# A change to a kernel

A Trainium2 kernel in raw Bass. Each change is traced through the code before it is run; then its result is given, and at the end why.

## The inputs

From the reference program:

~~~python
D_MODEL = 1024
BATCH = 1
SEQ = 256
DEPTH = 2
D_MIX = D_MODEL
D_FF = 2816
NSA_HEADS = 8
NSA_KV_GROUPS = 2
NSA_HEAD_DIM = 64
NSA_GROUP_SIZE = NSA_HEADS // NSA_KV_GROUPS
NSA_OUT = NSA_HEADS * NSA_HEAD_DIM
NSA_KV_DIM = NSA_KV_GROUPS * NSA_HEAD_DIM
CMP_BLOCK = 32
CMP_STRIDE = 16
SLC_BLOCK = 64
SLC_TOPK = 8
WINDOW = 512
Q_BLOCK = 128
POOL_WINDOWS = (2, 4, 8, 16)
POOL_GROUPS = 4
POOL_GROUP_DIM = 64
POOL_DIM = POOL_GROUPS * POOL_GROUP_DIM
GLA_HEADS = 4
GLA_KEY_DIM = 32
GLA_VAL_DIM = 64
GLA_GATE_RANK = 16
GLA_TAU = 16.0
GLA_CHUNK = 64
GLA_QK = GLA_HEADS * GLA_KEY_DIM
GLA_OUT = GLA_HEADS * GLA_VAL_DIM
IN_SPLITS = (NSA_OUT, NSA_KV_DIM, NSA_KV_DIM, NSA_KV_DIM, NSA_KV_DIM, NSA_KV_DIM, NSA_KV_DIM,
             3 * NSA_HEADS, POOL_DIM, GLA_QK, GLA_QK, GLA_OUT, GLA_GATE_RANK, GLA_OUT)
D_IN = NSA_OUT + 6 * NSA_KV_DIM + 3 * NSA_HEADS + POOL_DIM + 2 * GLA_QK + 2 * GLA_OUT + GLA_GATE_RANK
ALPHA = (2.0 * DEPTH) ** 0.25
LN_EPS = 1e-5
def setup_inputs(seed=0):
    out = dict(first_inputs(seed))
    for name, value in second_inputs(seed + 1).items():
        if name != "x":
            out[name + "_2"] = value
    return out
def setup_inputs(seed=0):
    import zlib
    import numpy as np
    out = dict(_drawn_inputs(seed))
    spreads = {}
    factors = {'cmp_pe': 3.684,
     'gla_ba': 3.363,
     'gla_norm_g': 3.501,
     'ada_b_2': 2.834,
     'ln_mix_b_2': 3.331,
     'ln_ffn_g_2': 8.388,
     'ln_ffn_b_2': 9.415,
     'mlstm_conv_b_2': 4.379,
     'mlstm_norm_w_2': 35.122,
     'mlstm_skip_2': 42.294,
     's5_lambda_re_2': 64.0,
     's5_lambda_im_2': 54.36,
     's5_b_re_2': 47.824,
     's5_b_im_2': 63.448,
     's5_c_re_2': 63.232,
     's5_c_im_2': 49.792,
     's5_log_dt_2': 40.752,
     's5_b_glu_2': 23.86,
     'ln_mix_g_2': 3.007}
    for name, (base, spread) in spreads.items():
        noise = np.random.default_rng([zlib.crc32(name.encode()), seed]).standard_normal(out[name].shape)
        drawn = base * np.exp(spread * noise) if base else spread * noise
        out[name] = __import__('jax').numpy.asarray(drawn.astype(out[name].dtype))
    for name, factor in factors.items():
        out[name] = (out[name] * factor).astype(out[name].dtype)
    return out
~~~

## The kernel

This version passes the check below. Parts that the changes do not touch are left out, as marked.

~~~python
from contextlib import ExitStack
import numpy as np
import concourse.bass as bass
from concourse import mybir
F32 = mybir.dt.float32
F32R = mybir.dt.float32r
U32 = mybir.dt.uint32
ALU = mybir.AluOpType
ACT = mybir.ActivationFunctionType
AX_X = mybir.AxisListType.X
P = 128
SEQ = 256
NT = SEQ // P
D = 1024
KD = D // P
# ... lines 16 to 48 left out
def shape_constants():
# ... lines 50 to 83 left out
    for name, a in parts.items():
        a = np.asarray(a, np.float32)
        at[name] = (start, a.shape[1])
        cols.append(a)
# ... lines 88 to 97 left out
class Events:
    def __init__(self, sem, names):
        self.sem, self.names = sem, list(names)
        self.at = {n: i + 1 for i, n in enumerate(self.names)}
        assert len(self.at) == len(self.names)
        self.made = 0
    def inc(self, name, rep=0):
        assert self.at[name] + rep * len(self.names) == self.made + 1, (name, self.names[self.made % len(self.names)])
        self.made += 1
        return self.sem, 1
    def after(self, name, rep=0):
        return self.sem, rep * len(self.names) + self.at[name]
class Panel:
    def __init__(self, slot, landed, over, before):
        self.slot, self.landed, self.over, self.before = slot, landed, over, before
class Ring:
# ... lines 114 to 116 left out
    def take(self, slot=None, dmas=1, over=None):
# ... lines 118 to 124 left out
        before, self.over[slot] = self.over[slot], [over, over]
        return Panel(slot, self.landed[slot][0], over, [b for i, b in enumerate(before) if b is not None and b not in before[:i]])
    def take_place(self, place, over):
        slot, at = divmod(place, 2)
        self.landed[slot][at] += 16
        before, self.over[slot][at] = self.over[slot][at], over
# ... lines 131 to 133 left out
        self.place, self.landed, self.before = place, landed, before
# ... lines 135 to 153 left out
def program(nc, A, out, const_at, stages, ctx):
    def sb(name, shape, dt=F32):
        return ctx.enter_context(nc.sbuf_tensor(name, shape, dt))
    def sem(name):
        return ctx.enter_context(nc.semaphore(name))
    psum = ctx.enter_context(nc.psum_tensor("psum", [P, 8, 512], F32))
# ... lines 160 to 267 left out
    mixA = Events(sem("mix_act"), ["ga", "gaT", "abs", "ex", "ln1", "eb", "enb", "ekd", "sr", "q0", "q1", "kdT", "kskw", "vs", "vw",
# ... lines 269 to 274 left out
    outH = Events(sem("mix_out_high"), [f"w{i}" for i in range(4)])
    outL = Events(sem("mix_out_low"), [f"w{i}" for i in range(4)])
    mixedL = Events(sem("mix_mixed_low"), ["pool2", "oC", "oT0", "oT1"])
    mixG = Events(sem("mix_pool"), ["zeros", "sr"])
    eight = range(8)
    turned = [f"{t}{i}" for t in range(NT) for i in range(4)]
    mlP = Events(sem("ml_pe"), [f"in{j}" for j in range(9)] + ["reps"] + [f"in{j}" for j in range(9, 16)] +
                 ["gates", "v0", "v1", "gsel"] + [f"v{j}" for j in range(2, 8)] + ["F"] + [f"q{j}" for j in six] +
                 ["abc", "q6", "q7", "S0", "S1", "T0", "T1"] + [f"n{j}" for j in eight] + [f"h{i}" for i in turned] +
                 ["wo0", "wo1", "wo2"])
    mlA = Events(sem("ml_act"), ["xh0", "up0", "xh1", "xh2", "up1"] + [n for j in eight for n in (f"up{j + 2}", f"in{j}")] +
                 [n for j in range(8, 16) for n in (f"up{j + 2}", f"in{j}", f"xc{j - 8}") if n not in ("up16", "up17")] +
                 ["parts", "abs", "ex", "ln1", "wh00", "wh01"] + [f"q{j}" for j in eight] +
                 ["E0", "E1", "em", "wh10", "wh11", "T0", "T1", "skip0", "hstd0", "skip1", "skip2", "skip3"] +
                 [f"yh0{i}" for i in range(4)] + ["hstd1", "wh20"] + [f"yh1{i}" for i in range(4)] +
                 ["wh21", "wh30", "wh31"])
    mlV = Events(sem("ml_dve"), ["xl0", "lo0", "xl1", "xl2", "lo1"] +
                 [n for j in eight for n in (f"lo{j + 2}", f"conv{j}", "spread") if n != "spread" or j == 6] +
                 ["lo10", "gate_fold", "lo11", "qk_fold", "lo12", "bd_v"] + [f"lo{j}" for j in range(13, 16)] + ["bd_q", "v0", "v1", "v2", "gts"] +
                 [f"v{j}" for j in range(3, 8)] +
                 ["logf", "diag", "wl00", "wl01", "am0", "am1", "m0", "m1", "sd0", "wl10", "wl11", "sd1", "mv0", "hn0",
                  "hs00", "hs01", "hs02", "hs03", "yl00", "yl01", "mv1", "hn1", "hs10", "hs11", "yl02", "yl03",
                  "hs12", "hs13", "yl10", "yl11", "wl20", "wl21", "wl30", "wl31", "yl12", "yl13"])
# ... lines 298 to 308 stand in the diff
                names.append(f"kb{k - 1}")
            if odd:
                names.append(f"ct{k}")
            elif k >= 2:
                names.append(f"y{k - 2}")
        return names + [f"y{KD - 1}"]
    def s5_act_order():
        names = ["phase1", "bt4", "bt5"]
        for k in range(KD):
            if 0 < k and k + 1 < KD:
                names.append(f"phase{k + 1}")
# ... lines 320 to 340 stand in the diff
    s5A = Events(sem("s5_act"), ["dt", "mag", "abs", "cos", "mag2", "phase0", "abs0", "rot0"] + [f"bt{i}" for i in range(4)] + s5_act_order() +
                 ["bias", "up0", "up1", "up2", "gelu1", "xh1", "up3", "sig00", "sig01"] +
                 [f"up{i}" for i in range(4, 8)] + ["sig10", "sig11"])
    s5V = Events(sem("s5_dve"), ["lam_dt", "turn", "b_wide", "b_next", "angle0"] + s5_dve_order())
    s5G = Events(sem("s5_pool"), ["ct_clear", "two_rows"] + [n for k in range(KD) for n in (f"x{2 * k}", f"x{2 * k + 1}", f"c{k}")])
    rg = Ring(ring_freed)
    PN = {}
    def plan_ffn(key):
        base = FFN_HALVES * (5 if key == "moe" else key)
        for i in range(FFN_HALVES):
            PN[key, i] = rg.take_place(PLACE_OF[i], (halves_used, base + i + 1))
        PN[key, "upper"] = [rg.take(slot, dmas=0, over=(halves_used, base + FFN_HALVES)) for slot in (3, TAIL)]
        rg.next = 2
    STRIDE = {}
    for st in stages:
        if st.startswith("ffn"):
            plan_ffn(int(st[3:]))
        elif st.startswith("mix"):
            l = int(st[3:])
            PN["mix", l, "upper"] = rg.take(TAIL, dmas=0, over=(acc_done, 1 + l))
            for i in range(len(IN_PANELS)):
                if i == 3:
                    PN["mix", l, "w1"] = rg.take(3, dmas=4, over=mixP.after("cmp0", l))
# ... lines 364 to 377 left out
        elif st == "s5":
            for name in "sx":
                PN["s5", "scratch_" + name] = rg.take(dmas=0, over=s5P.after("y7") if name == "x" else s5G.after(f"x{S5_UNITS - 1}"))
# ... lines 381 to 394 left out
    def landed_half(pn, e=None):
        slot, at = divmod(pn.place, 2)
        n = pn.landed if e is None else e * STRIDE["landed"][slot][at] + pn.landed
        return (ring_landed, half_landed)[at][slot], n
    def place(pn, of=None):
        slot, at = divmod(pn.place, 2)
        return (ring if of is None else of)[:, slot, at * HALF:(at + 1) * HALF]
    def panel(pn, k, w, first=0):
        return slot_of(pn)[:, first:first + k * w].rearrange("p (k w) -> p k w", w=w)
# ... lines 404 to 459 left out
    def second_params_sp(sp):
        def load(dst, src):
            load_param(sp, second_params_landed, NSECOND, dst, src)
        for i, name in enumerate(("mlstm_wq_2", "mlstm_wk_2", "mlstm_wv_2")):
# ... lines 464 to 467 left out
    def columns_act(act):
        act.wait_ge(param_cols, 4)
        act.copy(cols_a[:, :], psum[:, 0, 0:120]).then_inc(param_ready, 1)
        act.copy(cols_b[:, :], psum[:, 1, 0:110]).then_inc(param_ready, 1)
        act.copy(lam[:, :], psum[:, 2, 0:96]).then_inc(param_ready, 1)
        act.copy(pe_col[:, :, :], psum[:, 3, 0:4 * CMP_BLOCK].rearrange("p (v j) -> p v j", v=4)).then_inc(param_ready, 1)
# ... lines 474 to 485 left out
    def columns_dve(dve):
        dve.wait_ge(params_landed, NPARAM[0])
        dve.tensor_copy(lam_nat[64:96, :].rearrange("s (g p) -> s g p", g=2),
                        dt_nat[64:96, :].unsqueeze(2).to_broadcast([32, 2, S5_P])).then_inc(param_rows, 1)
    def start_pe(pe):
        pe.wait_ge(consts_landed, 16)
        for _ in range(8):
            pe.matmul(psum[:, 4, 0:P], ident, ident, start=True, stop=True)
# ... lines 494 to 496 left out
    def columns_pe(pe):
        pe.wait_ge(params_landed, NPARAM[0])
        pe.wait_ge(param_rows, 2)
        pe.transpose(psum[:, 0, 0:120], cols_a_nat[0:120, :], ident[0:120, 0:120]).then_inc(param_cols, 1)
        pe.transpose(psum[:, 1, 0:110], cols_b_nat[0:110, :], ident[0:110, 0:110]).then_inc(param_cols, 1)
        pe.transpose(psum[:, 2, 0:96], lam_nat[:, :], ident[0:96, 0:96]).then_inc(param_cols, 1)
        for v in range(4):
            last = pe.transpose(psum[:, 3, v * CMP_BLOCK:(v + 1) * CMP_BLOCK],
                                pe_nat[:, v, :, :].rearrange("j a d -> j (a d)"), ident[0:CMP_BLOCK, 0:CMP_BLOCK])
        last.then_inc(param_cols, 1)
    def turn_x(pe, q, t):
# ... lines 508 to 510 left out
        for b in range(2):
# ... lines 512 to 515 left out
            for k in range(4):
                last = pe.transpose(psum[:, 2 * t + b, k * P:(k + 1) * P],
                                    x[:, t, (4 * b + k) * P:(4 * b + k + 1) * P], ident)
            last.then_inc(x_turned, 1)
    def copy_xT_act(act, q, t):
        for b in range(2):
# ... lines 522 to 525 left out
            act.copy(dst, psum[:, i, :].rearrange("p (k n) -> p k n", k=4)).then_inc(xT_ready, 1)
    def modulate(eng, q, i):
        l, w = divmod(q - 6, 2)
        t, b = divmod(i, 2)
        eng.wait_ge(x_turned, 4 * q + i + 1)
        for k in range(4):
            dst, src = xT[:, 4 * b + k, t * P:(t + 1) * P], psum[:, i, k * P:(k + 1) * P]
# ... lines 533 to 544 left out
    def split_xT_dve(dve, q, t):
        for b in range(2):
# ... lines 547 to 549 left out
            dve.tensor_tensor(xT_r[:, part[0], part[1]], psum[:, i, :].rearrange("p (k n) -> p k n", k=4),
# ... lines 551 to 555 left out
        part = slice(t * P, (t + 1) * P)
        dve.wait_ge(xh_ready, NT * n + t + 1)
        dve.tensor_tensor(xT_r[:, :, part], xT[:, :, part], xh[:, t, :, :], ALU.subtract).then_inc(xl_ready, 2)
    def keep_busy(pe, at, times):
        for _ in range(times):
            pe.matmul(psum[:, at, :], ones, const("bands")[:, 0:512], start=True, stop=True)
# ... lines 562 to 580 left out
    def ln_dve(dve, step, m, source, ready, between=None, measured=None, own=None):
# ... lines 582 to 624 left out
        def scale_halves(t):
# ... lines 626 to 629 left out
            for i, signal in enumerate((x_columns, x_ready)):
# ... lines 631 to 667 left out
    def acc(t, half=None):
        if half is None:
            return psum[:, 4 + 2 * t:6 + 2 * t, :].rearrange("p b n -> p (b n)")
        return psum[:, 4 + 2 * t + half, :]
# ... lines 672 to 706 left out
    class Pass:
        def __init__(self, key, tiles=NT, e=None):
# ... lines 709 to 713 left out
            self.first = key * NG if e is None else e * (NC * tiles) + 5 * NG
# ... lines 715 to 723 left out
        def banks(self, c, t):
            b = 2 * self.tiles * ((c + 1) % 2) + 2 * t
            return psum[:, b, :], psum[:, b + 1, :]
        def groups(self, c):
            return self.first + self.tiles * (c + 1)
        def before(self, g, lag=2):
            v = self.first + (g - lag + 1)
            return v if not isinstance(v, int) or v > 0 else None
    def half_of(i):
        if i < UP_HALVES:
            c, j = divmod(i, 4)
# ... lines 735 to 763 left out
    def ffn_pe(pe, r):
# ... lines 765 to 806 left out
        def opening():
# ... lines 808 to 810 left out
            for i in range(3):
                ups.append(upper[i].rearrange("p (k n) -> p k n", n=w))
                lows.append(place(PN[key, i], ring_r).rearrange("p (k n) -> p k n", n=w))
            def products(i, t, x_part, w_parts, start=False, stop=False):
                dst = r.banks(0, t)[i // 2][:, 0:w]
                pairs = [(k, w_) for k in range(4) for w_ in w_parts]
                for n, (k, w_) in enumerate(pairs):
# ... lines 818 to 922 left out
        def turn(c):
            for t in range(tiles):
                g = tiles * c + t
                pe.wait_ge(h_ready, r.first + (g + 1))
# ... lines 927 to 993 left out
        before = PN[r.key, "upper"][i // 2].before if r.e is None and i < UPPERS else []
# ... lines 995 to 1010 left out
    def ffn_act(act, r):
# ... lines 1012 to 1022 left out
        def copy_h(c):
            nf = CHUNKS[c][1] // P
            for t in range(tiles):
                act.wait_ge(h_turned, r.first + (tiles * c + t + 1))
# ... lines 1027 to 1062 left out
    def ffn_dve(dve, step, r):
        tiles = r.tiles
        def hidden(c):
# ... lines 1066 to 1068 left out
            for t in range(tiles):
# ... lines 1070 to 1073 left out
                dve.wait_ge(act_ready, r.first + (g + 1))
                dve.tensor_tensor(h[:, g % 2, 0:w], act_g[:, g % 2, 0:w], r.banks(c, t)[1][:, 0:w], ALU.mult)\
                   .then_inc(h_ready, 1)
        def lower_h(c):
            nf = CHUNKS[c][1] // P
            for t in range(tiles):
                part = slice(4 * c, 4 * c + nf), slice(t * P, (t + 1) * P)
                dve.wait_ge(hT_ready, r.first + (tiles * c + t + 1))
# ... lines 1082 to 1085 left out
        for i in range(FFN_HALVES):
# ... lines 1087 to 1124 left out
            if r.n == 4 and "s5" in stages and i == UP_HALVES + 8:
                s5_angle_dve(dve, 0)
# ... lines 1127 to 1155 left out
    def mod_out(dve, n, c, sums):
        i = n * NC + c
        l, a = divmod(i, 12)
        v, part = divmod(a, 2)
# ... lines 1160 to 1178 left out
    def load_ada(pool, i):
        l, a = divmod(i, 12)
# ... lines 1181 to 1185 left out
    def gate_pool(pool, n):
        for c in range(NC):
# ... lines 1188 to 1192 left out
            l, a = divmod(i, 12)
            v, part = divmod(a, 2)
# ... lines 1195 to 1261 left out
    def bank(i):
        return psum[:, i, :]
    def mix_sp(sp, l):
        w = rows(A["w_in"][l])
        for i, (c0, n) in enumerate(IN_PANELS):
# ... lines 1267 to 1290 left out
    def mix_acc(t):
        first = 0 if t == 0 else 6
        return psum[:, first:first + 2, :].rearrange("p b n -> p (b n)")
    def decay_gate(t):
        return bank(5 - 2 * t)[:, 0:16 + GLA_H * GLA_V]
    def mix_pe(pe, l, q):
        def features(dst, i, first, m):
            w = IN_PANELS[i][1]
            pe.wait_ge(*landed(pn[i]))
            for k in range(KD):
                mm = pe.matmul(dst, panel(pn[i], KD, w)[:, k, first:first + m], xT[:, k, :], start=k == 0, stop=k == KD - 1)
            return mm
        def tokens(dst, i, first, m, t):
            w = IN_PANELS[i][1]
            pe.wait_ge(*landed(pn[i]))
            for k in range(KD):
                mm = pe.matmul(dst, xT[:, k, t * P:(t + 1) * P], panel(pn[i], KD, w)[:, k, first:first + m],
# ... lines 1308 to 1311 left out
        def scores(i):
# ... lines 1313 to 1316 left out
            seen = mask_r[:, 2 * P - nk:2 * P].unsqueeze(1).to_broadcast([P, nr, nk])
# ... lines 1318 to 1402 left out
        for n, dst in enumerate((half(5, 1), half(4, 0), half(5, 0))):
# ... lines 1404 to 1434 left out
        def compress(v, js):
            for j in js:
                late, pos = divmod(j, CMP_STRIDE)
# ... lines 1438 to 1479 left out
        pe.matmul(bank(3).rearrange("p (r n) -> p r n", r=2), mask_r[:, 0:P], mask_r.unsqueeze(1).to_broadcast([P, 2, 2 * P]),
# ... lines 1481 to 1523 left out
    def mix_act(act, step, l):
# ... lines 1525 to 1531 left out
        act.activation(gl_abs, gl_min, ACT.Abs).then_inc(*mixA.inc("abs", l))
        act.wait_ge(*mixA.after("abs", l))
# ... lines 1534 to 1624 left out
    def mix_dve(dve, step, l):
# ... lines 1626 to 1640 left out
        dve.tensor_tensor(gl_ekd.rearrange("p (n c) -> p n c", c=GLA_CHUNK),
                          b4[:, :, GLA_CHUNK - 1:GLA_CHUNK].to_broadcast([P, 4, GLA_CHUNK]), b4, ALU.subtract)\
# ... lines 1643 to 1653 left out
        keep = const("gla_keep").bitcast(U32).unsqueeze(1).to_broadcast([P, NT, P])
# ... lines 1655 to 1658 left out
        for n, (of, first) in enumerate(((5, SEQ), (4, 0), (5, 0))):
            for hh in range(GLA_H):
                part, cols = slice(hh * GLA_K, (hh + 1) * GLA_K), slice(hh * GLA_V, (hh + 1) * GLA_V)
                dS = bank(of)[part, first:first + SEQ][:, cols]
# ... lines 1663 to 1673 left out
        for v in range(2):
            for late in range(2):
                ins = dve.tensor_tensor(
# ... lines 1677 to 1679 left out
                    .to_broadcast([P, SEQ // CMP_STRIDE, CMP_STRIDE]), ALU.add)
# ... lines 1681 to 1686 left out
        def largest(i):
            t, b, r0, nr, nk, at = unit(i)
            dve.wait_ge(*mixP.after(f"s{i}", l))
            src = psum[:, at:at + 2, :].rearrange("p b (r n) -> p (b r) n", n=nk)
            dve.tensor_reduce(nmax[:, i, 0:GROUPS * nr], src, AX_X, ALU.max, negate=True).then_inc(*mixV.inc(f"m{i}", l))
        def probs(i):
# ... lines 1693 to 1699 left out
            dve.tensor_tensor(p, p, o_w[:, i, 0:n].unsqueeze(2).to_broadcast([P, n, nk]), ALU.mult)\
# ... lines 1701 to 1710 left out
        for t in range(NT):
            link(dve.tensor_tensor(oC[:, t, :].rearrange("p (h d) -> p h d", d=GLA_V),
                                   bank(1 + 2 * t)[:, 0:256].rearrange("p (h d) -> p h d", d=GLA_V),
                                   ss[:, t, :].unsqueeze(2).to_broadcast([P, GLA_H, GLA_V]), ALU.mult))
# ... lines 1715 to 1722 left out
        dve.tensor_copy(g1rep[:, :, :], g1[:, 1, :].unsqueeze(1).to_broadcast([P, HEADS, CMP_STRIDE]))\
# ... lines 1724 to 1727 left out
        dve.tensor_tensor(vblk[:, :, :, :].rearrange("p r g d -> p g r d"),
                          bank(0)[:, P:2 * P].rearrange("p (g d) -> p g d", g=GROUPS).unsqueeze(2)
                          .to_broadcast([P, GROUPS, REP, HD]),
                          const("head_rows").rearrange("p (g r) -> p g r", g=GROUPS).unsqueeze(3)
                          .to_broadcast([P, GROUPS, REP, HD]), ALU.mult).then_inc(*mixV.inc("vblk", l))
# ... lines 1733 to 1735 left out
        for g in range(GROUPS):
            first = 0 if g else SEQ
            ins = dve.tensor_tensor(
                pc[:, :, g * REP:(g + 1) * REP, :],
                bank(2 * g)[:, first:first + P].rearrange("p (t r n) -> p t r n", t=NT, r=REP),
                const("cmp_bias").rearrange("p (t n) -> p t n", t=NT).unsqueeze(2).to_broadcast([P, NT, REP, CMP_STRIDE]),
# ... lines 1742 to 1746 left out
        dve.tensor_tensor(pcf, pcf, pc_max.unsqueeze(2).to_broadcast([P, NT * HEADS, CMP_STRIDE]), ALU.subtract)\
# ... lines 1748 to 1751 left out
        link(dve.tensor_tensor(pc[:, :, :, :], pc[:, :, :, :],
                               const("cmp_seen").rearrange("p (t n) -> p t n", t=NT).unsqueeze(2)
                               .to_broadcast([P, NT, HEADS, CMP_STRIDE]), ALU.mult))
# ... lines 1755 to 1759 left out
        dve.tensor_tensor(pcf, pcf, pc_sum.unsqueeze(2).to_broadcast([P, NT * HEADS, CMP_STRIDE]), ALU.mult)\
# ... lines 1761 to 1787 left out
    def mix_pool(pool, step, l):
# ... lines 1789 to 1795 left out
        pool.tensor_tensor(sr[:, :, :], sr[:, :, :], gla_norm[:, l, :].unsqueeze(1).to_broadcast([P, NT, GLA_H * GLA_V]),
# ... lines 1797 to 1870 left out
    def ml_acc(t):
        first = 2 + 4 * t
        return psum[:, first:first + 2, :].rearrange("p b n -> p (b n)")
    VALUE_BANKS = (2, 3, 0, 1, 6, 7, 4, 5)
    def ml_scores(t):
        return bank(5) if t == 0 else psum[:, 0:2, :].rearrange("p b n -> p (b n)")
    def ml_turned(t):
        return bank(6) if t == 0 else psum[:, 4:6, :].rearrange("p b n -> p (b n)")
# ... lines 1879 to 1921 left out
    def mlstm_pe(pe):
# ... lines 1923 to 1973 left out
        for which, src in enumerate((xc, xm)[::-1]):
# ... lines 1975 to 1985 left out
        for j in range(8):
            t, c4 = divmod(j, 4)
# ... lines 1988 to 2010 left out
        for j in range(NP2):
# ... lines 2012 to 2015 left out
            if j == 5:
                pe.wait_ge(*mlV.after("diag"))
                for t, to in enumerate((4, 7)):
# ... lines 2019 to 2055 left out
        def high_out(t, i):
            pe.wait_ge(*mlA.after(f"yh{t}{i}"))
            for k in range(4):
                j, at = divmod(k, 2)
                pe.wait_ge(*mlV.after(f"wl{i}{j}"))
                own = y_high[:, 4 * i + k, t * P:(t + 1) * P]
                for part in (out_high(i, j), out_raw(i, j, ring_r)):
                    part = part.rearrange("p (k n) -> p k n", n=D)
                    for half in range(2):
                        dst, cols = columns(t, half)
                        pe.matmul(dst, own, part[:, at, cols], start=first[t, half], stop=False)
                        first[t, half] = False
        def low_out(t, i):
# ... lines 2069 to 2072 left out
            for k, half in order:
                j, at = divmod(k, 2)
# ... lines 2075 to 2084 left out
        first = {(t, half): True for t in range(NT) for half in range(2)}
# ... lines 2086 to 2100 left out
    def mlstm_act(act, step):
# ... lines 2102 to 2120 left out
        act.activation(logf[:, :, :], gts[:, :, ML_HEADS:], ACT.Abs).then_inc(*mlA.inc("abs"))
        act.wait_ge(*mlA.after("abs"))
# ... lines 2123 to 2162 left out
    def mlstm_dve(dve, step):
# ... lines 2164 to 2167 left out
        def build_bd(buf, w, name):
            dve.tensor_tensor(block_diag(buf),
                              w.unsqueeze(2).to_broadcast([P, ML_T, P // QKV_BLOCK, QKV_BLOCK]),
                              const("blk4").unsqueeze(1).unsqueeze(3).to_broadcast([P, ML_T, P // QKV_BLOCK, QKV_BLOCK]),
                              ALU.mult).then_inc(*mlV.inc(name))
        for j in range(NP2):
# ... lines 2174 to 2188 left out
            if j == 6:
                for o in range(QKV_BLOCK):
                    ins = dve.tensor_scalar(ml_spread[:, o, :].rearrange("p (n i) -> p n i", i=QKV_BLOCK),
                                            const("blk4").unsqueeze(2).to_broadcast([P, P // QKV_BLOCK, QKV_BLOCK]),
# ... lines 2193 to 2198 left out
        for o in range(QKV_BLOCK):
            by_o = qkv_w[:, :, :, o].rearrange("p i t -> p (i t)").unsqueeze(2).to_broadcast([P, 3 * ML_T, 2 * ML_HEADS])
# ... lines 2201 to 2221 left out
        def copy_v(j):
            t, c4 = divmod(j, 4)
# ... lines 2224 to 2228 left out
        dve.tensor_tensor(gts[:, :, :], bank(7)[:, 0:2 * 2 * ML_HEADS].rearrange("p (t g) -> p t g", t=NT),
                          gate_b[:, :].unsqueeze(1).to_broadcast([P, NT, 2 * ML_HEADS]), ALU.add).then_inc(*mlV.inc("gts"))
# ... lines 2231 to 2242 left out
        for t in range(NT):
            ins = dve.tensor_tensor(diag[:, t, :, :], ident.unsqueeze(1).to_broadcast([P, ML_HEADS, P]),
                                    ml_a[:, t, :].unsqueeze(2).to_broadcast([P, ML_HEADS, P]), ALU.mult)
# ... lines 2246 to 2249 left out
        causal = const("causal")[:, P:2 * P].unsqueeze(1).to_broadcast([P, ML_HEADS, P])
# ... lines 2251 to 2275 left out
        def moments(n):
            t, hh = divmod(n, ML_HEADS)
# ... lines 2278 to 2331 left out
    QUAD = 4
    TURN = 6.2831850
    PAIRS = SEQ // 2
    rot_odd = Carve().take(2, QUAD, PAIRS)
# ... lines 2336 to 2338 left out
    by_cos = cv.take(2, 2, 2, PAIRS)
    kernel_0 = cv.take(2, P)
    c_part = cv.take(2, QUAD, 2 * S5_H)
# ... lines 2342 to 2345 left out
    CT = cv.take(2, 3, QUAD, 2 * S5_H)
# ... lines 2347 to 2349 left out
    rot_even = cv.take(2, QUAD, PAIRS)
    phase = cv.take(QUAD, PAIRS)
    CT_next = cv.take(2, 3, QUAD, 2 * S5_H)
# ... lines 2353 to 2361 left out
    whole_first, whole = (psum[:, b, :].rearrange("p (j n) -> p j n", n=PAIRS) for b in (3, 4))
# ... lines 2363 to 2365 left out
    lam_dt, turn, l_mag, l_sin, l_cos, l_abs, l_kr, l_ki, l_den, l_t1, l_t2, l_mag2, l_lr, l_kr2, l_ki2 = (
        cv.take(S5_T) for _ in range(15))
    l_re, l_im, l_logdt = lam[:, 0:S5_T], lam[:, S5_T:2 * S5_T], lam[:, 2 * S5_T:3 * S5_T]
    def s5_load_b(pool):
        pool.wait_ge(halves_used, 4 * FFN_HALVES + UP_HALVES)
        for i, part in enumerate(("re", "im")):
# ... lines 2372 to 2375 left out
    def s5_discrete_act(act):
        act.wait_ge(*s5V.after("lam_dt"))
        act.activation(l_mag, lam_dt, ACT.Exp).then_inc(*s5A.inc("mag"))
        act.wait_ge(*s5V.after("turn"))
        act.activation(l_sin, turn, ACT.Sin, scale=TURN)
        act.activation(l_cos, turn, ACT.Abs).then_inc(*s5A.inc("abs"))
        act.wait_ge(*s5A.after("abs"))
        act.activation(l_cos, l_cos, ACT.Sin, scale=-TURN, bias=eps[:, 3:4]).then_inc(*s5A.inc("cos"))
        act.activation(l_mag2, lam_dt, ACT.Exp, scale=2.0).then_inc(*s5A.inc("mag2"))
    def s5_turns_dve(dve, step):
# ... lines 2386 to 2389 left out
        dve.tensor_tensor(lam_dt, l_re, l_abs, ALU.mult).then_inc(*s5V.inc("lam_dt"))
        link(dve.scalar_tensor_tensor(l_t1, l_im, 1.0 / (2.0 * np.pi), l_abs, ALU.mult, ALU.mult))
        link(dve.tensor_scalar(l_t2, l_t1, ROUND, ROUND, ALU.add, ALU.subtract))
        dve.tensor_tensor(turn, l_t1, l_t2, ALU.subtract).then_inc(*s5V.inc("turn"))
# ... lines 2394 to 2417 left out
    def s5_scale_b_dve(dve, step, piece):
        def link(ins):
            ins.then_inc(*step.one())
            dve.wait_ge(*step.now())
        dve.wait_ge(b_landed, 16 * 2)
        later, part = divmod(piece, 2)
        wide = (b_wide, b_next)[later]
        kr, ki = (v.unsqueeze(2).to_broadcast([P, S5_T, S5_H]) for v in ((l_kr, l_ki), (l_kr2, l_ki2))[later])
        own = const("b_own").unsqueeze(1).unsqueeze(3).to_broadcast([P, S5_T, 2, S5_H])
        dve.tensor_tensor(b_t1, kr, b_nat[:, part, :, :], ALU.mult)
        link(dve.tensor_tensor(b_t2, ki, b_nat[:, 1 - part, :, :], ALU.mult))
        link(dve.tensor_tensor(b_t1, b_t1, b_t2, ALU.add if part else ALU.subtract))
        ins = dve.tensor_tensor(wide[:, part, :, :, :], b_t1.unsqueeze(2).to_broadcast([P, S5_T, 2, S5_H]), own, ALU.mult)
        if part == 0:
            link(ins)
        else:
            ins.then_inc(*s5V.inc(("b_wide", "b_next")[later]))
            dve.wait_ge(*s5V.after(("b_wide", "b_next")[later]))
    def s5_states():
        s, xs = (slot_of(PN["s5", name]) for name in ("scratch_s", "scratch_x"))
        return (s.rearrange("p (i a j n) -> p i a j n", i=8, a=2, j=2),
                xs.rearrange("p (i a j n) -> p i a j n", i=2, a=4, j=QUAD))
    def s5_unit(n):
        k, u = divmod(n, 2)
        return k, (rot_even, rot_odd)[k % 2][:, :, 2 * u:2 * u + 2, :], slice(2 * u, 2 * u + 2)
# ... lines 2443 to 2449 stand in the diff
        sp.wait_ge(halves_used, 5 * FFN_HALVES)
        for i, part in enumerate(("re", "im")):
            src = A[f"s5_c_{part}_2"][0].rearrange("(t g) h p -> (g h) t p", g=KD)
            for copy in range(2):
                sp.dma_start(c_nat[:, i, :, copy * S5_P:(copy + 1) * S5_P], src).then_inc(c_landed, 16)
        sp.wait_ge(x_ready, NT * 8)
        sp.dma_start(z_row[0:2, :], A["s5_b_glu_2"][0].partition_broadcast(2)).then_inc(bias_landed, 16)
        w = rows(A["s5_w_glu_2"][0])
        for i in range(4):
            h_, value = divmod(i, 2)
            c0 = (1 - value) * D + h_ * CHUNK
            pn = PN["s5", "glu", i]
            load_panel(sp, pn, [(panel(pn, KD, CHUNK), w[:, :, c0:c0 + CHUNK])])
    def s5_pool(pool, step):
        scanned, prods = s5_states()
        pool.wait_ge(halves_used, 5 * FFN_HALVES)
        pool.memset(CT[:, :, :, :, :], 0.0).then_inc(*s5G.inc("ct_clear"))
        pool.tensor_scalar(glu_minus, const("token")[:, 0:1].to_broadcast([P, P]), 2.0, -1.0, ALU.is_lt, ALU.mult)\
            .then_inc(*s5G.inc("two_rows"))
        for b in PN["s5", "scratch_x"].before:
            pool.wait_ge(*b)
        for n in range(S5_UNITS):
            k, r, j = s5_unit(n)
            pool.wait_ge(*s5V.after(f"scan{n}"))
# ... lines 2474 to 2480 left out
            pool.wait_ge(*s5A.after(f"cr{k}"))
# ... lines 2482 to 2487 left out
    def s5_angles(act, k):
        if k > 0:
            act.wait_ge(*s5A.after(f"rot{k - 1}"))
        for j in range(QUAD):
            turns = turn[:, QUAD * k + j:QUAD * k + j + 1]
# ... lines 2493 to 2495 left out
    def s5_angle_dve(dve, k):
        dve.wait_ge(*s5A.after(f"phase{k}"))
        dve.scalar_tensor_tensor(phase, whole if k > 0 else whole_first, ROUND, phase, ALU.subtract, ALU.subtract)\
           .then_inc(*s5V.inc(f"angle{k}"))
    def s5_rotations(act, k):
        r = (rot_even, rot_odd)[k % 2]
        act.wait_ge(*s5V.after(f"angle{k}"))
        if k >= 2:
            act.wait_ge(*s5V.after(f"w{2 * k - 3}"))
            act.wait_ge(*s5G.after(f"x{2 * k - 3}"))
        act.activation(r[:, 1, :, :], phase, ACT.Sin, scale=-TURN)
        act.activation(r[:, 0, :, :], phase, ACT.Abs).then_inc(*s5A.inc(f"abs{k}"))
        act.wait_ge(*s5A.after(f"abs{k}"))
        act.activation(r[:, 0, :, :], r[:, 0, :, :], ACT.Sin, scale=-TURN, bias=eps[:, 3:4]).then_inc(*s5A.inc(f"rot{k}"))
    def s5_copy_b(act, i):
        act.wait_ge(*s5P.after(f"bt{i}"))
        half, which = divmod(i, 4)
        act.copy(BT[:, which // 2, which % 2, 4 * half:4 * half + 4, :], bank(turned_b(i)).rearrange("p (k n) -> p k n", n=P))\
           .then_inc(*s5A.inc(f"bt{i}"))
    def s5_act(act, step):
        def place_c(k):
            act.wait_ge(*s5P.after(f"ct{k}"))
            if k == 0:
                act.wait_ge(*s5G.after("ct_clear"))
            if k >= 2:
                act.wait_ge(*s5P.after(f"y{k - 2}"))
            for g in range(2):
                own = slice(g * S5_P, (g + 1) * S5_P)
                for v, (part, sign) in enumerate(((0, 1.0), (1, -1.0), (0, -1.0))):
                    src = bank(7)[own, part * P:(part + 1) * P].rearrange("p (j g h) -> p j g h", j=QUAD, g=2)
                    ins = act.mul(CT[own, k % 2, v, :, g * S5_H:(g + 1) * S5_H], src[:, :, g, :], sign)
            ins.then_inc(*s5A.inc(f"ct{k}"))
        def scaled_c(k):
            act.wait_ge(*s5A.after(f"ct{k}"))
            for j in range(QUAD):
                ins = act.mul(CT_next[:, k % 2, :, j, :], CT[:, k % 2, :, j, :], l_lr[:, QUAD * k + j:QUAD * k + j + 1])
            ins.then_inc(*s5A.inc(f"cr{k}"))
        def copy_kernel(k):
            act.wait_ge(*s5P.after(f"kb{k}"))
            act.copy(kernel_0[:, k % 2, :], bank(7)[:, SEQ:SEQ + P]).then_inc(*s5A.inc(f"kc{k}"))
        s5_angles(act, 1)
        s5_copy_b(act, 4)
        s5_copy_b(act, 5)
        for k in range(KD):
            if 0 < k and k + 1 < KD:
                s5_angles(act, k + 1)
# ... lines 2542 to 2551 stand in the diff
                s5_copy_b(act, 7)
        copy_kernel(KD - 1)
        act.wait_ge(bias_landed, 16)
        act.copy(bias_hi, z_row[0:2, :]).then_inc(*s5A.inc("bias"))
        glu_upper_act(act, 0, None)
        glu_upper_act(act, 1, None)
        glu_upper_act(act, 2, None)
        gelu(act, 1)
        glu_upper_act(act, 3, s5G.after(f"x{S5_UNITS - 1}"))
        gate_sig(act, 0, 0)
        gate_sig(act, 0, 1)
        glu_upper_act(act, 4, s5P.after("gate01"))
        glu_upper_act(act, 5, None)
        glu_upper_act(act, 6, s5P.after("val01"))
        glu_upper_act(act, 7, None)
        gate_sig(act, 1, 0)
    def gelu(act, half):
        k1 = KD // 2 * (half + 1)
        act.wait_ge(*s5V.after(f"y{k1 - 1}"))
        part = slice(k1 - KD // 2, k1)
        act.activation(xT[:, part, :], xT[:, part, :], ACT.Gelu_apprx_tanh).then_inc(*s5A.inc(f"gelu{half}"))
        act.wait_ge(*s5A.after(f"gelu{half}"))
# ... lines 2574 to 2578 left out
        return glu_hi[2 * (i // 2 % 2) + i % 2]
    def glu_upper_act(act, i, freed):
        if freed is not None:
            act.wait_ge(*freed)
        act.wait_ge(*landed(PN["s5", "glu", i // 2]))
        act.copy(glu_high(i), glu_place(i, ring)).then_inc(*s5A.inc(f"up{i}"))
    def glu_lower_dve(dve, i):
        dve.wait_ge(*s5A.after(f"up{i}"))
        dve.tensor_tensor(glu_place(i, ring_r), glu_place(i, ring), glu_high(i), ALU.subtract).then_inc(*s5V.inc(f"low{i}"))
    def gate_sig(act, h_, t):
        act.wait_ge(*s5P.after(f"gate{h_}{t}"))
        act.wait_ge(*s5G.after(f"c{KD - 1}"))
        act.activation(sig[:, 2 * h_ + t, :], glu_sum(2 * h_, t), ACT.Sigmoid).then_inc(*s5A.inc(f"sig{h_}{t}"))
    def s5_dve(dve, step):
        scanned, _ = s5_states()
        def skip_u(k):
            dve.wait_ge(*s5P.after(f"y{k}"))
            steps_of = xT[:, k, :].rearrange("p (m i) -> p m i", i=2)
            dve.scalar_tensor_tensor(steps_of, steps_of, col_a("s5_d", k),
                                     bank(6 - k % 2)[:, 0:SEQ].rearrange("p (i m) -> p m i", i=2),
                                     ALU.mult, ALU.add)\
               .then_inc(*s5V.inc(f"y{k}"))
        for b in PN["s5", "scratch_s"].before:
# ... lines 2602 to 2608 stand in the diff
            if n % 2 == 0:
                dve.wait_ge(*s5A.after(f"rot{k}"))
            if n >= 2:
# ... lines 2612 to 2622 stand in the diff
            for jj in range(2):
                state = QUAD * k + 2 * (n % 2) + jj
                mag = l_mag2[:, state:state + 1].to_broadcast([P, PAIRS])
# ... lines 2626 to 2633 stand in the diff
            dve.tensor_tensor(xT_r[:, part, :], xT[:, part, :], glu_xh[:, part, :], ALU.subtract).then_inc(*s5V.inc(f"xl{half}"))
        low_x(0)
        skip_u(KD - 2)
        glu_lower_dve(dve, 0)
        dve.wait_ge(*s5P.after(f"kb{KD - 1}"))
        dve.tensor_scalar(bias_parts.rearrange("p (a n) -> p a n", n=P), ones.unsqueeze(1).to_broadcast([P, HALF // P, P]), 0.0, None, ALU.mult)\
           .then_inc(*s5V.inc("bias_clear"))
        dve.wait_ge(*s5A.after("bias"))
        dve.tensor_copy(z_row[0:1, :], bias_hi[0:1, :]).then_inc(*s5V.inc("bias_row"))
        skip_u(KD - 1)
        dve.wait_ge(*s5V.after("bias_row"))
        dve.scalar_tensor_tensor(bias_parts[0:2, :], bias_hi, const("token")[0:2, 0:1], z_row[0:2, :], ALU.mult, ALU.subtract)\
           .then_inc(*s5V.inc("bias_low"))
        low_x(1)
        glu_lower_dve(dve, 1)
        for i in range(2, 6):
            glu_lower_dve(dve, i)
        dve.wait_ge(lnp_landed, lnp_count(8))
        for t in range(NT):
            gated_dve(dve, step, 0, t)
        for i in range(6, 8):
            glu_lower_dve(dve, i)
# ... lines 2656 to 2667 left out
    def s5_turn_b_pe(pe):
        pe.wait_ge(*s5V.after("angle0"))
# ... lines 2670 to 2678 left out
    def turn_b(pe, i):
        half, which = divmod(i, 4)
        for k in range(4):
            s0 = QUAD * (4 * half + k)
            mm = pe.transpose(bank(turned_b(i))[:, k * P:(k + 1) * P],
                              (b_wide, b_next)[which // 2][:, which % 2, s0:s0 + QUAD, :, :].rearrange("p s g h -> p (s g h)"),
# ... lines 2685 to 2689 left out
    def s5_pe(pe):
# ... lines 2691 to 2694 left out
        def outputs(k):
# ... lines 2696 to 2698 left out
            else:
                pe.wait_ge(*s5V.after(f"y{k - 2}"))
            even, odd = (bank(6 - k % 2)[:, i * PAIRS:(i + 1) * PAIRS] for i in range(2))
            for i, v in enumerate((0, 1, 1, 2)):
                for j in range(QUAD):
                    pe.matmul(even[channels(j), :], CT[:, k % 2, v, j, :], prods[:, k % 2, i, j, :], start=i == 0, stop=i == 3)
            pe.wait_ge(*s5A.after(f"kc{k}"))
            pe.matmul(odd, kernel_0[:, k % 2, :], x_at[:, k, 1, :], start=True, stop=True)
            pe.wait_ge(*s5G.after(f"c{k}"))
            for i, v in enumerate((0, 1, 1, 2)):
                for j in range(QUAD):
                    mm = pe.matmul(odd[channels(j), :], CT_next[:, k % 2, v, j, :], prods[:, k % 2, i, j, :],
                                   start=False, stop=True, skip_group_check=True)
            mm.then_inc(*s5P.inc(f"y{k}"))
        def turn_c(k):
            if k == 0:
                pe.wait_ge(c_landed, 16 * 4)
                pe.wait_ge(*s5V.after("k_zero"))
            elif k == 1:
                pe.wait_ge(*s5A.after("ct0"))
            for i in range(2):
                mm = pe.transpose(bank(7)[:, i * P:(i + 1) * P], c_nat[:, i, k, :], ident)
            mm.then_inc(*s5P.inc(f"ct{k}"))
        def same_step(k):
            pe.wait_ge(*s5A.after(f"ct{k}"))
            if k >= 1:
                pe.wait_ge(*s5A.after(f"kc{k - 1}"))
            for part in range(2):
                for j in range(QUAD):
                    mm = pe.matmul(bank(7)[channels(j), SEQ + 32 * j:SEQ + 32 * j + 32],
                                   b_wide[:, part, QUAD * k + j, :, :].rearrange("p g h -> p (g h)"), CT[:, k % 2, part, j, :],
                                   start=part == 0, stop=part == 1)
# ... lines 2731 to 2738 stand in the diff
                for j in range(2):
                    rows_ = channels(2 * u + j)
                    pe.matmul(driven(n)[:, i, j, :], BT[rows_, 0, i, k, :], x_at[rows_, k, 0, :], start=True, stop=True)
                for j in range(2):
                    rows_ = channels(2 * u + j)
                    mm = pe.matmul(driven(n)[:, i, j, 1:PAIRS], BT[rows_, 1, i, k, :], x_at[rows_, k, 1, 0:PAIRS - 1],
# ... lines 2745 to 2754 stand in the diff
                        pe.wait_ge(*s5A.after(f"bt{i - 2}"))
                    turn_b(pe, i)
            if (odd or n == S5_UNITS) and k >= 1:
                same_step(k - 1)
            if odd:
                turn_c(k)
            elif k >= 2:
                outputs(k - 2)
        def value(p, t, half, x_low, w_low, first=False):
            of = xT_r if x_low else glu_xh
            w = glu_place(2 * p + half, ring_r) if w_low else glu_high(2 * p + half)
            for k in range(KD // 2):
                pe.matmul(glu_sum(p, t), of[:, KD // 2 * half + k, t * P:(t + 1) * P], w[:, k, :],
                          start=first and k == 0, stop=False)
        def biased(p, t):
            h_, is_value = divmod(p, 2)
            c0 = (1 - is_value) * D + h_ * CHUNK
            pe.wait_ge(*s5V.after("bias_low"))
            pe.wait_ge(*s5G.after("two_rows"))
            pe.matmul(glu_sum(p, t), glu_minus, bias_parts[:, c0:c0 + CHUNK], start=False, stop=True)\
              .then_inc(*s5P.inc(f"{('gate', 'val')[is_value]}{h_}{t}"))
        pe.wait_ge(*s5V.after("scan14"))
# ... lines 2777 to 2780 left out
        pe.wait_ge(*s5V.after("xl0"))
# ... lines 2782 to 2784 left out
        pe.wait_ge(*s5V.after("low0"))
# ... lines 2786 to 2790 left out
        pe.wait_ge(*s5V.after("xl1"))
        for t in range(NT):
            value(0, t, 1, True, False)
        pe.wait_ge(*s5V.after("low1"))
# ... lines 2795 to 2797 left out
        for p, tiles in ((1, (0, 1)), (2, (0,)), (3, (0,)), (2, (1,)), (3, (1,))):
            for t in tiles:
# ... lines 2800 to 2803 left out
                for half in range(2):
                    pe.wait_ge(*s5V.after(f"low{2 * p + half}"))
# ... lines 2806 to 2836 left out
    def route_dve(dve, step):
# ... lines 2838 to 2840 left out
        def largest(values, v, one):
            link(dve.tensor_reduce(v, values, AX_X, ALU.max))
            link(dve.tensor_tensor(r_eq, values, v.to_broadcast(wide), ALU.is_ge))
            link(dve.scalar_tensor_tensor(r_eq, numbers, -float(EXPERTS), r_eq, ALU.add, ALU.mult))
            link(dve.tensor_reduce(r_at, r_eq, AX_X, ALU.min))
            link(dve.scalar_tensor_tensor(one, numbers, -float(EXPERTS), r_at.to_broadcast(wide), ALU.add, ALU.is_equal))
        numbers = const("experts").unsqueeze(1).to_broadcast(wide)
# ... lines 2848 to 2871 left out
        dve.tensor_tensor(r_g1, r_one, r_w1.to_broadcast(wide), ALU.mult)
        link(dve.tensor_tensor(r_g2, r_two, r_w2.to_broadcast(wide), ALU.mult))
        dve.tensor_tensor(expert_gate[:, :, :], r_g1, r_g2, ALU.add).then_inc(moe_added, 1)
        dve.wait_ge(moe_added, 1)
    def named_dve(dve, step):
# ... lines 2877 to 2879 left out
        numbers = const("experts").unsqueeze(1).to_broadcast(wide)
        link(dve.scalar_tensor_tensor(r_row, numbers, float(P), r_rank[:, :, 0:EXPERTS], ALU.mult, ALU.add))
        link(dve.memset(r_row[:, :, EXPERTS - 1:EXPERTS], 0.0))
        for i, one in enumerate((r_one, r_two)):
# ... lines 2884 to 2931 left out
        for part in parts:
# ... lines 2933 to 2937 left out
        for part in parts:
# ... lines 2939 to 2941 left out
        for part in parts:
# ... lines 2943 to 2959 left out
    def sums_pool(pool):
        pool.wait_ge(rows_named, 1)
        pool.wait_ge(y_stored, 16 * (EXPERTS - 1))
        for i, dst in enumerate((z, y_sum)):
# ... lines 2964 to 2970 left out
    def summed_dve(dve, piece):
        t, which = divmod(piece, 3)
# ... lines 2973 to 3141 left out
        for st, earlier, later in zip(stages, [""] + stages, stages[1:] + [""]):
# ... lines 3143 to 3219 left out
    def _(dve):
        step = Count(dve_step)
        start_dve(dve)
        for st, earlier, later in zip(stages, [""] + stages, stages[1:] + [""]):
# ... lines 3224 to 3231 left out
            elif st.startswith("ln"):
# ... lines 3233 to 3253 left out
                elif m == 8:
                    ln_dve(dve, step, m, None, [s5V.after("low7")] * NT, own=lambda t: gated_dve(dve, step, 1, t))
# ... lines 3256 to 3292 left out
        for st, earlier, later in zip(stages, [""] + stages, stages[1:] + [""]):
# ... lines 3294 to 3336 left out
def prepare(nc, inputs, upto=None):
    const_at, consts = shape_constants()
    arrays = {"in_" + name: np.ascontiguousarray(inputs[name]) for name in INPUTS}
# ... lines 3340 to 3345 left out
def kernel(**inputs):
# ... lines 3347 to 3349 left out
    arrays = prepare(nc, inputs)
    result = run_bass_kernel_spmd(nc, [arrays], core_ids=[0])
    return result.results[0]["out"]
~~~

## The check

Each version is built for the chip and then run in the instruction-level simulator with its race detector on. The run must end, and the outputs must be finite and agree with the reference within bounds. A version can fail by a data race, a semaphore race, a deadlock, NaN or inf, wrong values, a read of memory that it has not written, or a refusal by the build. The simulator fills memory that was never written with NaN and refuses most reads of bytes that still belong to an earlier tile.

## Change 1, to the kernel above

~~~diff
--- before.py
+++ after.py
@@ -298,11 +298,11 @@
     mlG = Events(sem("ml_pool"), ["zeros"] + [f"y{i}" for i in turned])
     S5_UNITS = 2 * KD
     def s5_pe_order():
-        names = []
+        names = ["bu0"]
         for n in range(S5_UNITS + 1):
             k, odd = divmod(n, 2)
-            if n < S5_UNITS:
-                names.append(f"bu{n}")
+            if n + 1 < S5_UNITS:
+                names.append(f"bu{n + 1}")
             if n in (0, 2):
                 names += [f"bt{4 + n}", f"bt{5 + n}"]
             if (odd or n == S5_UNITS) and k >= 1:
@@ -320,21 +320,24 @@
             names.append(f"ct{k}")
             if k >= 1:
                 names.append(f"kc{k - 1}")
-            names.append(f"cr{k}")
-            names += [f"abs{k + 1}", f"rot{k + 1}"] if k + 1 < KD else ["gelu0", "xh0"]
+            names += [f"abs{k + 1}", f"rot{k + 1}", f"cr{k}"] if k + 1 < KD else [f"cr{k}", "gelu0", "xh0"]
             if k == 0:
                 names += ["bt6", "bt7"]
         return names + [f"kc{KD - 1}"]
     def s5_dve_order():
         names = ["k_zero"]
-        for n in range(S5_UNITS):
+        for n in range(S5_UNITS + 1):
             k, odd = divmod(n, 2)
-            names += [f"w{n}", f"in{n}"]
-            if n == 0 or odd and 0 < k and k + 1 < KD:
-                names.append(f"angle{k + 1}")
-            names.append(f"scan{n}")
-            if odd and k >= 2:
-                names.append(f"y{k - 2}")
+            if n < S5_UNITS:
+                names.append(f"w{n}")
+            if n >= 1:
+                names.append(f"scan{n - 1}")
+                if not odd and k >= 3:
+                    names.append(f"y{k - 3}")
+            if n < S5_UNITS:
+                names.append(f"in{n}")
+                if not odd and k + 1 < KD:
+                    names.append(f"angle{k + 1}")
         return names + ["xl0", f"y{KD - 2}", "low0", "bias_clear", "bias_row", f"y{KD - 1}", "bias_low", "xl1", "low1"] + [f"low{i}" for i in range(2, 8)]
     s5P = Events(sem("s5_pe"), [f"bt{i}" for i in range(4)] + s5_pe_order() +
                  ["gate00", "gate01", "val00", "val01", "gate10", "val10", "gate11", "val11"])
@@ -2443,7 +2446,8 @@
     def both(r):
         return r.unsqueeze(1).to_broadcast([P, 2, 2, PAIRS])
     def driven(n):
-        return psum[:, 2 * (n % 2):2 * (n % 2) + 2, 0:SEQ].rearrange("p j (a n) -> p a j n", a=2)
+        first = SEQ * (n // 2 % 2)
+        return psum[:, 2 * (n % 2):2 * (n % 2) + 2, first:first + SEQ].rearrange("p j (a n) -> p a j n", a=2)
     def lam_of(v, k, n):
         return v[:, QUAD * k:QUAD * (k + 1)].unsqueeze(1).unsqueeze(3).to_broadcast([P, n, QUAD, 2 * S5_H])
     def s5_sp(sp):
@@ -2542,10 +2546,10 @@
             place_c(k)
             if k >= 1:
                 copy_kernel(k - 1)
-            scaled_c(k)
             if k + 1 < KD:
                 s5_rotations(act, k + 1)
-            else:
+            scaled_c(k)
+            if k + 1 == KD:
                 gelu(act, 0)
             if k == 0:
                 s5_copy_b(act, 6)
@@ -2602,7 +2606,7 @@
             dve.wait_ge(*b)
         dve.wait_ge(*s5A.after("bt3"))
         dve.memset(bank(7)[:, SEQ:SEQ + P], 0.0).then_inc(*s5V.inc("k_zero"))
-        for n in range(S5_UNITS):
+        def rotated(n):
             (k, r, _), bu = s5_unit(n), driven(n)
             cosines = by_cos[:, n % 2]
             dve.wait_ge(*s5P.after(f"bu{n}"))
@@ -2612,11 +2616,13 @@
                 dve.wait_ge(*s5V.after(f"in{n - 2}"))
             dve.tensor_tensor(cosines, bu, both(r[:, 0]), ALU.mult)
             dve.tensor_tensor(bu, bu, both(r[:, 1]), ALU.mult).then_inc(*s5V.inc(f"w{n}"))
+        def joined(n):
+            bu, cosines = driven(n), by_cos[:, n % 2]
             dve.wait_ge(*s5V.after(f"w{n}"))
             dve.tensor_tensor(bu[:, 1], cosines[:, 0], bu[:, 1], ALU.add)
             dve.tensor_tensor(bu[:, 0], cosines[:, 1], bu[:, 0], ALU.subtract).then_inc(*s5V.inc(f"in{n}"))
-            if n == 0 or n % 2 and 0 < k and k + 1 < KD:
-                s5_angle_dve(dve, k + 1)
+        def scans(n):
+            k, bu = n // 2, driven(n)
             dve.wait_ge(*s5V.after(f"in{n}"))
             if n >= 8:
                 dve.wait_ge(*s5G.after(f"x{n - 8}"))
@@ -2626,8 +2632,18 @@
                 for i in range(2):
                     ins = dve.tensor_tensor_scan(scanned[:, n % 8, i, jj, :], mag, bu[:, 1 - i, jj, :], 0.0, ALU.mult, ALU.add)
             ins.then_inc(*s5V.inc(f"scan{n}"))
-            if n % 2 and k >= 2:
-                skip_u(k - 2)
+        for n in range(S5_UNITS + 1):
+            k, odd = divmod(n, 2)
+            if n < S5_UNITS:
+                rotated(n)
+            if n >= 1:
+                scans(n - 1)
+                if not odd and k >= 3:
+                    skip_u(k - 3)
+            if n < S5_UNITS:
+                joined(n)
+                if not odd and k + 1 < KD:
+                    s5_angle_dve(dve, k + 1)
         def low_x(half):
             part = slice(KD // 2 * half, KD // 2 * (half + 1))
             dve.wait_ge(*s5A.after(f"xh{half}"))
@@ -2731,8 +2747,8 @@
             mm.then_inc(*s5P.inc(f"kb{k}"))
         def inputs(n):
             k, u = divmod(n, 2)
-            if n >= 2:
-                pe.wait_ge(*s5V.after(f"scan{n - 2}"))
+            if n >= 4:
+                pe.wait_ge(*s5V.after(f"scan{n - 4}"))
             if n == KD:
                 pe.wait_ge(*s5A.after("bt7"))
             for i in range(2):
@@ -2745,10 +2761,11 @@
                                    start=False, stop=True, skip_group_check=True)
             mm.then_inc(*s5P.inc(f"bu{n}"))
         pe.wait_ge(*s5A.after("bt3"))
+        inputs(0)
         for n in range(S5_UNITS + 1):
             k, odd = divmod(n, 2)
-            if n < S5_UNITS:
-                inputs(n)
+            if n + 1 < S5_UNITS:
+                inputs(n + 1)
             if n in (0, 2):
                 for i in (4 + n, 5 + n):
                     if n == 2:
~~~

### Trace

1. The diff, in order.
 - `s5_pe_order`: "bu0" goes first, then `bu{n+1}` in trip n (semaphore `s5_pe`).
 - `s5_act_order`: `cr{k}` moves after `abs{k+1}`, `rot{k+1}`.
 - `s5_dve_order`: 17 trips, with w(n), scan(n-1), y(k-3), in(n), angle(k+1).
 - `driven(n)`: still banks 2*(n%2) and the next, but columns 0:256 or 256:512 by n//2%2.
 - `s5_act`: `scaled_c` follows `s5_rotations`.
 - `s5_dve`: the body is split into `rotated`, `joined` and `scans`, pipelined by one unit.
 - `inputs(n)`: waits for scan(n-4) from n=4 instead of scan(n-2) from n=2.
 - PE loop: `inputs(0)` is hoisted, and `inputs(n+1)` runs in trip n.

2. Do the names match the increments on PE? Code: inputs(0); trip 0 gives bu1, bt4, bt5; trip 1 gives bu2, ct0; trip 2 gives bu3, bt6, bt7; trip 3 gives bu4, kb0, ct1. Trip 15 has no bu, then kb6, ct7; trip 16 has kb7, y6. The list has "bu0" and the same conditions, with y7 appended for the later output. The assertion in `inc` is met.

3. DVE names. Trip 0: w0, in0, angle1. Trip 1: w1, scan0, in1. Trip 2: w2, scan1, in2, angle2. Trip 6: w6, scan5, y0, in6, angle4. Trip 14: w14, scan13, y4, in14, with no angle since k+1 is 8. Trip 16: scan15, y5. The calls follow the same order. Angles 1 to 7 and y0 to y5 each occur once, and y6, y7 stand in the tail. This closes.

4. ACT names. At k=0: ct0, abs1, rot1, cr0, bt6, bt7. At k=7: ct7, kc6, cr7, gelu0, then the xh0 of `gelu`. The code calls `scaled_c(k)` after the rotations and `gelu(act, 0)` only when k+1 is KD. Equal.

5. Does the new order close a cycle? Take DVE trip 2k: rotated(2k) needs bu(2k) and rot(k).
 - bu(2k) is issued in PE trip 2k-1 and needs scan(2k-4), made in DVE trip 2k-3.
 - rot(k) is in ACT trip k-1, behind ct(k-1), kb(k-2) and, by `place_c`, PE's y(k-3). It needs angle(k) from DVE trip 2k-2, w(2k-3), and x(2k-3), which needs scan(2k-3) of DVE trip 2k-2.
 - PE's y(k-3) stands in trip 2k-2 and needs the DVE's y(k-5), from DVE trip 2k-4.
 - angle(k+1) at the end of DVE trip 2k needs phase(k+1), which follows rot(k) and cr(k-1).
 All of these lie earlier. For k=1, rot1 needs angle1 of trip 0, and phase1 precedes it. `inputs(8)` in PE trip 7 needs bt7, made in ACT trip 0. `skip_u(5)` in DVE trip 16 needs PE's y5 of trip 14. No cycle appears in the printed waits.

6. Is `by_cos[:, n % 2]` overwritten early? rotated(2) writes slot 0 after `dve.wait_ge(*s5V.after(f"in{n - 2}"))`, so joined(0) has finished. joined(n) waits w(n), and scans(n) waits in(n). The same-engine read-after-write accesses stay guarded. The `scanned` slot n%8 keeps its wait for x(n-8).

7. Does moving cr(k) expose CT_next? `place_c(k)` waited for y(k-2), the last reader of that slot, and `scaled_c` still waits ct(k). Pool waits cr(k). `phase` is safe too: `s5_angles(k)` waits rot(k-1), and angle(k) waits phase(k).

8. Are the bytes of `driven` protected? Unit 0: banks 0,1, columns 0:256. Unit 1: banks 2,3, columns 0:256. Unit 2: banks 0,1, columns 256:512. Unit 3: banks 2,3, columns 256:512. Unit 4 returns to unit 0's bytes and waits scan0; unit 15 waits scan11, its own place. In bytes no overlap is unguarded. `whole_first` fills bank 3, which unit 3 now touches at 256:512. Its reader angle0 precedes `s5_turn_b_pe`, which waits for angle0 before issuing any turns, so that closes.

9. Do the accumulation bits survive? `start=True` in inputs(2) clears bits across bank 0 or 1, including unit 0's columns. Unit 0's matmuls already stand ahead on the PE, and the Trainium skill's PSUM page says matmuls clear bits, not data. Nothing later accumulates onto unit 0's result. Inside one unit, the i=0 second product precedes the i=1 start in that bank. The values survive.

10. Are the banks themselves protected? The old `inputs(2)` waited for scan0, so PE never wrote banks 0,1 while DVE was on unit 0. Now the only guard is `if n >= 4: pe.wait_ge(*s5V.after(f"scan{n - 4}"))`, so inputs(2) has no wait of its own. PE issues inputs(0), inputs(1), bt4, bt5, inputs(2). DVE, once bu0 and rot0 are met, runs `dve.tensor_tensor(cosines, bu, both(r[:, 0]), ALU.mult)`, reading banks 0,1 on all 128 partitions. The next instruction writes them. The turns before inputs(2) show no wait for w0, in0 or scan0 in the printed trip-0 code; lines 2685 to 2689 end `turn_b` unseen and are unchanged.

11. Does any later wait restore the order? For n=6 (banks 2,3, columns 256:512) PE waits scan2. DVE may be on unit 4 in banks 0,1 or have unit 3 or 5 in flight. inputs(6) is in banks 0,1 by 6%2=0, which corrects the bank pair just given: driven(6) is banks 0,1, columns 256:512, after scan2. DVE then holds unit 4 in banks 0,1, columns 0:256, for w4, in4 and scan4. inputs(6) stands in PE trip 5, after inputs(5), which waits scan1, and trip 4's outputs(0), which needs c0. None of these implies scan4. A PE write and DVE accesses of the same banks in all four quadrants are unordered again, and every pair n, n+2 repeats it.

12. Is disjointness of columns enough? The skill's PSUM page states that two engines in one bank and quadrant collide even at disjoint columns, raising `PSUM_COLLISION`, and its rule is to guard by bank × quadrant, not by address. Output partitions are the full 128 here, since `driven(n)[:, i, j, :]` keeps all of them, so no quadrant separation helps.

13. The glue at the end: PE waits scan14 before its later work. Banks 0,1 are last used by unit 14, so that boundary keeps its meaning.

14. Weighing. Event order, dependency cycles, SBUF reuse and accumulated values close. The halves of a bank now serve as separate buffers while PE fills one and VectorE works in the other, with the scan(n-2) wait removed. That unordered bank access is first met at inputs(2) against w0, in0 and scan0. The forecast is a PSUM bank conflict, with remaining doubt about whether the detector flags disjoint columns.

Verdict before the run: it fails with a data race (chance of passing: 33 in 100).

### Result

The version failed with a data race.

~~~text
PsumBankConflict: PSUM bank conflict (core 0): DVE READ(psum) and the earlier PE WRITE(psum) both use PSUM bank 0, partitions 0-31, and nothing orders them: the earlier instruction is PE instruction #7015 and engine DVE is only synchronized with PE instructions through #6994.
Prior Instruction I-15471 :  PE Matmult out=[dt.float32@psum_set+384:[[4096, 128], [1, 128]]] in=[dt.float32@xT_set+256:[[2048, 32], [2, 128]], dt.float32@arena_set+7296:[[18480, 32], [1, 128]]] start_tensor_calc=True stop_tensor_calc=True tile_size=(32, 128) tile_position=(0, 0) 
Current Instruction I-6406 : DVE TensorTensor wait:S[s5_act]>=8 out=[dt.float32@arena_set+4096:[[18480, 128], [1, 512]]] in=[dt.float32@psum_set:[[4096, 128], [128, 2], [512, 2], [1, 128]], dt.float32@arena_set+11264:[[18480, 128], [0, 2], [1, 256]]] op=AluOpType.mult 
~~~

## Trying a fix

Step 10 found it: PE #7015, writing `psum+384`, is the fifth matmul of `inputs(2)`; the DVE read, waiting `s5_act>=8` (rot0), is w0's first multiply. Synchronization stops at #6994, bu0. `inputs(n)` needs scan(n-2); moving halves to other banks would mix row tiles.

~~~diff
--- before.py
+++ after.py
@@ -2748,6 +2748,6 @@
         def inputs(n):
             k, u = divmod(n, 2)
-            if n >= 4:
-                pe.wait_ge(*s5V.after(f"scan{n - 4}"))
+            if n >= 2:
+                pe.wait_ge(*s5V.after(f"scan{n - 2}"))
             if n == KD:
                 pe.wait_ge(*s5A.after("bt7"))
~~~

Every bank pair now passes to unit n only after scan(n-2), its last DVE access; the other pair stays open, so the hoisted `inputs` and the pipelined DVE order remain. The new risk is a cycle: `inputs(n+1)` needs scan(n-1), made in DVE trip n after rotated(n), whose bu(n) was issued one PE trip earlier. ct, rot, angle and y also lie earlier. Left-out lines and a hidden later fault remain possible. Chance of passing: 88 in 100.

The patched version passed the check.

The run confirms that `scan{n - 2}` removes the bank conflict, and that no cycle or second fault appears in this check; the patched version was not run on a chip. The patch cures the fault, because the PE now waits for the last DVE access to the bank pair. It gives up having units n and n+2 in one pair at once. The alternating `first` in `driven` therefore buys nothing and could return to `0:SEQ`.

## Why change 1 failed

The rule comes from the message and the Trainium skill's PSUM page: order engines by bank × quadrant, disjoint columns notwithstanding. The kernel before the change was protected by the same wait, for scan(n-2) from n=2. A chip would be harmed when the accesses overlap in time: that page measured `PSUM_COLLISION` at disjoint columns too, and mostly wrong data in colliding reads.

The trace in hindsight. Step 10 decided it, and step 12 supplied the rule. Step 11 first placed unit 6 in banks 2,3 and corrected itself to banks 0,1, since 6%2=0. The result settles step 14's doubt whether the detector flags disjoint columns. Step 10 allowed for the unseen end of `turn_b`, and the message shows no order there. Step 13 leaned on left-out lines after the scan14 wait; the patched version passed with them unchanged. Step 11's repeats at later units were not shown separately, as the checker stopped at the first pair.

To carry over. When a change double-buffers PSUM by splitting a bank into column halves and relaxes the producer's wait, check every pair of engines by bank and quadrant, since disjoint columns do not remove the need for an ordering wait.
